# A change to a kernel

A Trainium2 kernel in raw Bass. Each change is traced through the code before it is run; then its result is given, and at the end why.

## The inputs

From the reference program:

~~~python
D_MODEL = 1024
BATCH = 1
SEQ = 256
DEPTH = 1
CHUNK = 64
Q_BLOCK = 128
MEM_LEN = 256
MEM_HEADS = 4
MEM_DIM = D_MODEL // MEM_HEADS
FOX_DIM = 64
FOX_W = D_MODEL // 4
FOX_HEADS = FOX_W // FOX_DIM
DIFF_QK_DIM = 32
DIFF_V_DIM = 2 * DIFF_QK_DIM
DIFF_W = D_MODEL // 4
DIFF_HEADS = DIFF_W // DIFF_V_DIM
HGRN_DIM = 128
HGRN_W = D_MODEL - FOX_W - DIFF_W
HGRN_HEADS = HGRN_W // HGRN_DIM
MIX_W = FOX_W + DIFF_W + HGRN_W
IN_SIZES = (FOX_W, FOX_W, FOX_W, FOX_HEADS, DIFF_W, DIFF_W, DIFF_W, HGRN_W, HGRN_W, HGRN_W, HGRN_W)
IN_W = sum(IN_SIZES)
N_EXPERTS = 16
N_GROUPS = 4
EXPERTS_PER_GROUP = N_EXPERTS // N_GROUPS
TOP_K = 2
EXPERT_FF = D_MODEL // 2
ALPHA = (2 * DEPTH) ** 0.25
BETA = (8 * DEPTH) ** -0.25
LN_EPS = 1e-5
DEPTH_2 = 2
HEAD_DIM = 64
N_SLOTS = D_MODEL // HEAD_DIM
A_HEADS = 8
A_LATENT = 128
IDX_HEADS = 8
IDX_DIM = 64
A_TOPK_MAX = 256
B_HEADS = 8
B_KV_HEADS = 2
B_WINDOW = 128
C_HEADS = 16
C_KV_HEADS = 2
CMP_BLOCK = 32
CMP_STRIDE = 16
SLC_BLOCK = 64
def setup_inputs(seed=0):
    out = dict(first_inputs(seed))
    for name, value in second_inputs(seed + 1).items():
        if name != "x":
            out[name + "_2"] = value
    return out
def setup_inputs(seed=0):
    import zlib
    import numpy as np
    out = dict(_drawn_inputs(seed))
    spreads = {}
    factors = {'lam_k2': 8.0,
     'diff_norm_g': 2.829,
     'hgrn_norm_g': 3.123,
     'ev_ckv_gain_2': 8.0,
     'ev_sinks_2': 64.0,
     'od_pe_k_2': 27.071,
     'od_pe_v_2': 4.287}
    for name, (base, spread) in spreads.items():
        noise = np.random.default_rng([zlib.crc32(name.encode()), seed]).standard_normal(out[name].shape)
        drawn = base * np.exp(spread * noise) if base else spread * noise
        out[name] = jnp.asarray(drawn.astype(out[name].dtype))
    for name, factor in factors.items():
        out[name] = (out[name] * factor).astype(out[name].dtype)
    return out
~~~

## The kernel

This version passes the check below. Parts that the changes do not touch are left out, as marked.

~~~python
import math
from contextlib import ExitStack
import numpy as np
import concourse.bass as bass
from concourse import mybir
ALU = mybir.AluOpType
ACT = mybir.ActivationFunctionType
AX = mybir.AxisListType
F32 = mybir.dt.float32
R32 = mybir.dt.float32r
P = 128
T = 256
TT = T // P
D = 1024
KT = D // P
COLS = 256
RING = 6
SLOT = KT * COLS
# ... lines 19 to 22 left out
NEG = -1e30
# ... lines 24 to 32 left out
N_CMP = 15
# ... lines 34 to 37 left out
def shape_constants():
    p = np.arange(P)
    q = np.arange(T)
    eye = np.eye(P)
    flip = np.eye(P)[::-1]
    tri = np.stack([(p[:, None] + P * t <= q[None, :]) for t in range(TT)], 1).reshape(P, -1)
    causal = np.stack([np.where(q[None, :] <= p[:, None] + P * t, 0.0, NEG) for t in range(TT)], 1).reshape(P, -1)
    chunk = np.stack([np.where(q[None, :] // 64 <= (p[:, None] + P * t) // 64, 0.0, NEG) for t in range(TT)],
                     1).reshape(P, -1)
    levels = []
    for b in LEVELS[1:]:
        s, t = p[:, None], p[None, :]
        levels.append((s // (2 * b) == t // (2 * b)) & (s % (2 * b) < b) & (t % (2 * b) >= b))
    levels.append(p[:, None] == p[None, :])
    levels = np.stack(levels, 1).reshape(P, -1)
    halves = (p[:, None] // 64 == p[None, :] // 64)
    ends = 16 * np.arange(N_CMP) + 31
# ... lines 55 to 61 stand in the diff
        at[name] = (off, a.shape[1])
        off += a.shape[1]
    wide = np.concatenate([np.asarray(a, np.float32) for _, a in parts], 1)
    def bucket(dist):
        n = np.maximum(dist, 1)
        log_b = 16 + (np.log(n / 16.0) / math.log(8.0) * 16).astype(np.int64)
        return np.where(dist < 16, np.maximum(dist, 0), np.minimum(log_b, BUCKETS - 1))
    def onehot(dist, ok):
        m = np.zeros((BUCKETS + 1, len(dist)))
        m[bucket(dist), np.arange(len(dist))] = ok
# ... lines 72 to 76 left out
    rows = np.stack([onehot(dist, dist >= 0), onehot(dist, (dist >= 0) & (dist < 128)), onehot(fwd, fwd >= 0)], 1)
# ... lines 78 to 82 left out
        self.slots, self.units, self.per = SLOTS // group, n_exp // group, ff // WIDE
# ... lines 84 to 105 left out
class Tally:
    def __init__(self, eng, sem):
        self.eng, self.sem, self.n = eng, sem, 0
    def did(self, ins):
        ins.then_inc(self.sem, 1)
        self.n += 1
    def wait(self):
        self.eng.wait_ge(self.sem, self.n)
def two_block_kernel(nc, I, out):
    ctx = ExitStack()
    with ctx:
# ... lines 117 to 123 left out
        def sem(name):
            return ctx.enter_context(nc.semaphore(name))
        ring, ring_r = sb_rounded("ring", [P, RING, SLOT])
        h, h_r = sb_rounded("h", [P, TT, D])
        hT, hT_r = sb_rounded("hT", [P, KT, T])
# ... lines 129 to 139 left out
        def const(name):
            o, n = CONST_AT[name]
            return cw[:, o:o + n]
        eye, flip, halves = const("eye"), const("flip"), const("halves")
        tri = const("tri").rearrange("p (a k) -> p a k", a=TT)
        causal = const("causal").rearrange("p (a k) -> p a k", a=TT)
# ... lines 146 to 151 stand in the diff
            o = small_used[0]
            small_used[0] += n
            assert small_used[0] <= 1500, small_used
            v = small[:, o:o + n]
            names = " ".join("abcd"[:len(shape)])
            return v if len(shape) == 1 else v.rearrange(f"p ({names}) -> p {names}",
                                                         **{c: s for c, s in zip("abcd", shape)})
        class Region:
            def __init__(self, start=0, memory=arena):
                self.at, self.memory = start, memory
            def get(self, *shape):
                n = int(np.prod(shape))
                v = self.memory[:, self.at:self.at + n]
                self.at += n
                assert self.at <= 15872, self.at
                names = " ".join("abcd"[:len(shape)])
                return v if len(shape) == 1 else v.rearrange(f"p ({names}) -> p {names}",
                                                             **{c: s for c, s in zip("abcd", shape)})
# ... lines 170 to 204 left out
        assert r.at + 4 * T <= 1536
# ... lines 206 to 209 left out
        ckv, cT, qlatT = r.get(TT, P), r.get(T), r.get(8, T)
        olatT = qlatT
        idx_act = r.get(2, TT, T)
        score = r.get(TT, T)
        work = r.get(TT, T)
# ... lines 215 to 228 stand in the diff
        wff = tiny(KT, FOX_H)
        foxb = tiny(FOX_H)
        lamv = tiny(4, 32)
        dng, hng = tiny(1), tiny(1)
        rw1, rb1, rw2 = tiny(KT, E1), tiny(E1), tiny(KT, E2)
        ckvg = tiny(P)
        sinks = tiny(8)
        peT = tiny(2, 32)
# ... lines 237 to 262 left out
        def pair(bank, w=T):
            return bank[:, 0:2 * w].rearrange("p (a b) -> p a b", a=2)
        x_in, mem_in, mem2_in = sem("x_in"), sem("mem_in"), sem("mem2_in")
        consts_in, params_in, table_in = sem("consts_in"), sem("params_in"), sem("table_in")
        gb_in = sem("gb_in")
        w_in = [sem(f"weights_in{i}") for i in range(RING)]
        out_stored = sem("out_stored")
        rows_out, rows_back = sem("bias_rows_out"), sem("bias_rows_back")
        set_up = sem("set_up")
        ln_done, normed_half = sem("ln_done"), sem("normed_half_ready")
        proj_ready, proj_saved = sem("proj_ready"), sem("proj_saved")
        res_ready, res_added = sem("res_ready"), sem("res_added")
        logits_ready, scored, max_ready = sem("logits_ready"), sem("scored"), sem("max_ready")
        exp_ready, probs_ready = sem("exp_ready"), sem("probs_ready")
        pt_ready, pt_saved, pv_done, o_saved = sem("pt_ready"), sem("pt_saved"), sem("pv_done"), sem("o_saved")
        dve_step, act_step, pool_step = sem("dve_step"), sem("act_step"), sem("pool_step")
        gu_ready, sg_ready, hid_ready = sem("gate_up_ready"), sem("silu_ready"), sem("hidden_ready")
        y_ready, y_added = sem("y_ready"), sem("y_added")
        to_act, from_act = sem("dve_to_act"), sem("act_to_dve")
        logf_ready = sem("log_forget_ready")
        squares_ready, y_normed = sem("squares_ready"), sem("y_normed")
        latents_ready, penalty_ready = sem("latents_ready"), sem("penalty_ready")
# ... lines 285 to 291 stand in the diff
        layers = {"moe1": Layer("moe1", ("w1", "w3", "w2"), 2, E1, FF1, False),
                  "moe2": Layer("moe2", ("moe_w_gate_2", "moe_w_up_2", "moe_w_down_2"), 1, E2, FF2, True)}
        for name, layer in layers.items():
            layer.q = {k: sem(f"{name}_{k}") for k in (
                "tokens_act", "tokens_dve", "picked", "gathered", "slots_act", "slots_dve", "high", "low_dve", "used",
                "silu", "hidden", "turned", "turned_act", "turned_dve", "marked", "marks_saved", "y_act", "y_dve", "scattered", "shifted",
                "added")}
            layer.q["w_in"] = [sem(f"{name}_weights_in{i}") for i in range(RING)]
        chosen_ready, counted = sem("experts_chosen"), sem("experts_counted")
        chunks = []
        freed = {}
        landed = [0] * RING
# ... lines 304 to 310 stand in the diff
            return c
        def wview(c, kt, w):
            return ring[:, c % RING, 0:kt * w].rearrange("p (a n) -> p a n", a=kt)
        def kxn(ap):
            return ap.rearrange("(a p) n -> p a n", p=P)
        units = []
        adds = []
        def unit(stage, kind, args, dest, func=ACT.Copy, scale=1.0):
            units.append((stage, kind, args, dest, func, scale))
# ... lines 320 to 326 stand in the diff
            return n[0], n[-1] + 1
        def add_span(stage):
            n = [i for i, u in enumerate(adds) if u[0] == stage]
            return n[0], n[-1] + 1
        def transposes(stage, src, dst, norm=None):
            for j in range(0, KT, 2):
                unit(stage, "tr", (src, j, norm), dst[:, j:j + 2, :])
        def project(stage, kind, x, src, dest, c0, n, func=ACT.Copy, scale=1.0, dstT=True):
            for j in range(n):
                c = chunk(kxn(src)[:, :, c0 + j * COLS:c0 + (j + 1) * COLS])
                d = dest[:, 2 * j:2 * j + 2, :] if kind == "T" else dest[:, :, j * COLS:(j + 1) * COLS]
                unit(stage, kind, (x, c, KT, COLS, 0, COLS), d, func, scale)
        def residual(stage, src, kt=KT):
# ... lines 340 to 356 left out
        def routed(name):
            layer = layers[name]
            layer.first = len(chunks)
            for i in range(RING):
                at = [m for m in layer.in_slot(i)][-1]
# ... lines 362 to 381 left out
        project("mix1", "T", hT, w, hqT, 1540, 2, func=ACT.Silu)
        project("mix1", "T", hT, w, hgT, 3076, 2, func=ACT.Silu)
# ... lines 384 to 387 left out
                 decay[:, 0, 2 * a:2 * a + 2, :])
        residual("out1", I["w_out"][0])
        transposes("ln1 transposed", h, hT, 1)
        project("mem1 queries", "T", hT, I["mem_wq"][0], mqT, 0, 4, scale=1.0 / 16)
        residual("mem1 out", I["mem_wo"][0])
# ... lines 393 to 398 stand in the diff
        for i in range(2):
            project(f"xa{i} keys", "T", memT, I["xa_w_k_2"][i], mkT, 0, 2)
            project(f"xa{i} values", "tok", memT, I["xa_w_v_2"][i], mv, 0, 2)
            for j in range(8 * i, 16):
                unit(f"bias tiles {i}", "flip", (j,), biasT[:, j, :])
            transposes(f"ln{3 * i + 3} transposed", h, hT, 3 * i + 3)
            if i == 0:
                w = I["ev_w_in_2"][0]
                c = chunk(kxn(w)[:, :, 512:640], w=128)
                unit("mix2", "tok", (hT, c, KT, 128, 0, 128), ckv)
                c = chunk(kxn(w)[:, :, 1152:1224], w=72)
# ... lines 410 to 414 left out
                project("mix2b", "T", hT, w, qaT, 0, 2)
                project("mix2b", "T", hT, w, qbT, 1224, 2, scale=0.125)
                c = chunk(kxn(w)[:, :, 1736:1992])
                unit("mix2b", "dup", (hT, c, KT, 256, 0, 2), kbT)
                unit("mix2b", "tok", (hT, c, KT, 256, 128, 128), vb)
                for j in (0, 4, 1, 5):
                    unit("latent queries", "uk", (j,), qlatT[:, j:j + 3:2, :], ACT.Copy, 0.125)
                unit("latent keys", "ctr", (), cT)
                for j in range(4):
                    unit("latent out", "uv", (j,), yT[:, j, :])
# ... lines 425 to 431 stand in the diff
                    unit("mix3", "dup", (hT, c, KT, 256, 0, 2), kd)
# ... lines 433 to 447 stand in the diff
                    adds.append(("compressed logits", None, par, None))
                for par in range(2):
                    unit("compressed probs", "pctr", (par,), pcT[:, par])
                residual("out3", I["od_w_out_2"][0])
            transposes(f"ln{3 * i + 4} transposed", h, hT, 3 * i + 4)
            project(f"xa{i} queries", "T", hT, I["xa_w_q_2"][i], mqT, 0, 2, scale=128.0 ** -0.5)
            residual(f"xa{i} out", I["xa_w_o_2"][i], 4)
            transposes(f"ln{3 * i + 5} transposed", h, hT, 3 * i + 5)
# ... lines 456 to 463 left out
        def attention(stage, items):
            m0, g0 = len(maps), len(groups)
            for members, dest in items:
                for n, mp in enumerate(members):
                    base = mp.setdefault("base", 0)
# ... lines 469 to 474 left out
        def half(j):
            return slice(64 * (j % 2), 64 * (j % 2) + 64)
# ... lines 477 to 479 left out
        def diff_map(j, c):
            rows = slice(32 * (2 * (j % 2) + c), 32 * (2 * (j % 2) + c) + 32)
# ... lines 482 to 499 left out
        def nsa_maps(j):
            g = j // 8
            out = []
            for branch, (k, v) in enumerate(((ksT, vs), (kwT, vw))):
                out.append(dict(qk=[(qcT[half(j), j // 2, :], k[half(j), g, :])], mask=bias_of(j),
                                coef=g3[:, :, 3 * j + 1 + branch], v=v[:, :, 64 * g:64 * g + 64], base=64 * (j % 2),
                                compressed=j if branch == 0 else None))
            return out
        attention("mix3", [(nsa_maps(2 * a) + nsa_maps(2 * a + 1), yT[:, a, :]) for a in range(8)])
        attention("xa1", [([dict(mp) for mp in members], dest) for members, dest in cross])
        def saved(stage):
            return span(stage)[1]
# ... lines 512 to 526 left out
        def crowded_rounds(eng, layer, one_round):
            at = list(layers).index(layer.name)
# ... lines 529 to 537 left out
        @block.sync
        def _(sp):
            sp.dma_start(h[:], I["x"][0].rearrange("(t p) d -> p t d", p=P)).then_inc(x_in, 16)
            sp.dma_start(mem_tok, I["mem"][0].rearrange("(t p) d -> p t d", p=P)).then_inc(mem_in, 16)
            def load(c):
# ... lines 543 to 550 stand in the diff
                        wu.rearrange("e (a p) (c n) -> e c p a n", p=P, n=COLS),
                        wd.rearrange("e (c f p) n -> e c p f n", p=P, f=2))
            def load_part(w, e, c, part, slot, landed_):
                kt = KT if part < 2 else 2
                sp.dma_start(ring[:, slot, :].rearrange("p (a n) -> p a n", a=kt),
                             w[bass.ds(e, 1), bass.ds(c, 1)].rearrange("e c p a n -> p (e c a) n"))\
                    .then_inc(landed_[slot], 16)
            def load_dense(first, steps, before, views):
                def step(c, par, g, peeled):
                    for part, w in enumerate(views):
                        if peeled:
                            sp.wait_ge(*freed[first + 3 * par + part - RING])
                        elif part < 2:
                            sp.wait_ge(gu_ready, g * 2 - 2)
                        else:
                            sp.wait_ge(y_ready, g * 4 - 4)
# ... lines 567 to 582 left out
            def load_round(layer, views, r):
                def load(u, s, n, i, where):
                    e, part, slot = u * layer.group + i % layer.group, i // layer.group, (layer.first + i) % RING
                    first_use = where == "first" and i < RING or layer.group == 1 and where == "second" and i >= 4
                    if not first_use:
                        d, j = layer.before({"first": 0, "second": 1, "last": "last"}.get(where), i)
                        prev = "first" if where == "first" or where == "second" and d < 0 else "in"
                        sp.wait_ge(layer.q["used"], layer.nth(layer.every, r, n + d, j, prev))
                    elif isinstance(r, int) and r == 0:
                        sp.wait_ge(*freed[layer.first + i % RING - RING])
# ... lines 593 to 599 left out
                def unit(u, begin, end):
                    for s in range(layer.per):
                        n = u * layer.per + s
                        where = "in"
                        if begin:
                            where = {0: "first", 1: "second"}.get(s, "in")
                        elif layer.per == 1 and u == 1:
                            where = "second"
                        for i in range(4 * layer.group):
                            load(u, s, n, i, where)
                        if not (begin and s == 0):
                            down(u if s else u - 1, (s - 1) % layer.per, n, where)
# ... lines 612 to 614 left out
                if not (isinstance(r, int) and r == 0):
                    sp.wait_ge(layer.q["used"], r * (layer.n * len(layer.every)))
                experts_loop(nc.sync.Fori, layer, unit)
                down(layer.units - 1, layer.per - 1, layer.n, "last")
            def load_routed(layer):
                views = routed_views(layer)
                load_round(layer, views, 0)
                sp.wait_ge(counted, 1 if layer.name == "moe1" else 2)
                def again(r):
                    load_round(layer, views, r)
                    sp.wait_ge(layer.q["added"], layer.adds(r, layer.units, 0))
                crowded_rounds(nc.sync, layer, again)
            at = 0
            for name in ("moe1", "dense", "moe2"):
# ... lines 629 to 631 left out
                if name == "dense":
                    _, steps, before = phases["dense"]
                    load_dense(first, steps, before, expert_views(*(I[x] for x in (
                        "ff_w_gate_2", "ff_w_up_2", "ff_w_down_2"))))
                    at = first + 3 * steps
                    continue
                load_routed(layers[name])
                at = first + RING
            assert at == len(chunks)
            sp.wait_ge(ln_done, 10)
            sp.dma_start(out[0].rearrange("(t p) d -> p t d", p=P), h[:]).then_inc(out_stored, 16)
            sp.wait_ge(out_stored, 16)
        @block.gpsimd
        def _(pool):
# ... lines 646 to 687 left out
            pool.wait_ge(proj_saved, saved("bias rows"))
# ... lines 689 to 712 left out
            first, steps, _ = phases["dense"]
# ... lines 714 to 741 left out
        def _(pe):
            mm = nc.tensor.matmul
            def weights(c):
                pe.wait_ge(w_in[c % RING], ready_at[c])
                _, kt, w = chunks[c]
                return wview(c, kt, w)
            def parts(first, par, part):
# ... lines 749 to 755 left out
            def emit(u):
                stage, kind, args, dest, _, _ = units[u]
                bank = B[2 + u % 2]
                if u >= 2:
                    pe.wait_ge(proj_saved, u - 1)
                if kind == "T":
                    x, c, kt, w, _, _ = args
                    wt = weights(c)
# ... lines 764 to 767 left out
                elif kind == "tok":
                    x, c, kt, w, c0, n = args
                    wt = weights(c) if c is not None else {"mix1": wff, "router1": rw1, "router2": rw2}[stage]
# ... lines 771 to 774 left out
                elif kind == "dup":
                    x, c, kt, w, c0, groups_ = args
                    wt = weights(c)
# ... lines 778 to 808 left out
                elif kind == "sumsq":
                    lhs, sq, _ = args
# ... lines 811 to 816 left out
                elif kind == "idx":
                    j = args[0]
                    for t in range(TT):
                        last = mm(bank[:, T * t:T * t + T], qiT[half(j), j // 2, P * t:P * t + P], kiT[half(j), :],
                                  start=True, stop=True)
                elif kind == "uv":
                    for a in range(2):
                        last = mm(bank[64 * a:64 * a + 64, 0:T], wuv[:, 2 * args[0] + a, :],
                                  olatT[:, 2 * args[0] + a, :], start=True, stop=True)
                elif kind == "cb":
                    for t in range(TT):
                        for n in range(N_CMP):
                            o = 255 + P * t - 16 * n - 31
# ... lines 830 to 845 stand in the diff
                            last = mm(bank[64 * b:64 * b + 64, 32 * g:32 * g + 32], w2kv[:, 0, :], geluT[:, 0, g, :],
                                      start=True, stop=True)
                elif kind == "vc":
                    for g in range(2):
                        for b in range(4):
                            last = mm(bank[32 * b:32 * b + 32, 64 * g:64 * g + 64], geluT[:, 1, g, :], w2kv[:, 1, :],
                                      start=True, stop=True)
                last.then_inc(proj_ready, 1)
            def run(stage):
                for u in range(*span(stage)):
                    emit(u)
            def add(stage, kt=KT):
                for a in range(*add_span(stage)):
                    _, c, kt, j = adds[a]
# ... lines 860 to 862 left out
                    wt = weights(c)
# ... lines 864 to 890 left out
            def values(m):
# ... lines 892 to 896 left out
                base, width = mp["base"], mp["v"].shape[2]
                first = mp["first"]
                if mp.get("compressed") is not None:
                    j = mp["compressed"]
                    rows = slice(32 * (j // 2 % 4), 32 * (j // 2 % 4) + N_CMP)
# ... lines 902 to 911 left out
            def attend(stage):
                m0, m1, _, _ = map_span[stage]
# ... lines 914 to 956 left out
            def expert_steps(name):
# ... lines 958 to 972 left out
                def down(i, par):
# ... lines 974 to 977 left out
                    for j in range(4):
                        t, c = j // 2, j % 2
                        pe.wait_ge(y_added, i * 8 + (4 * s + j + 1))
                        for f in range(2):
                            n, rows, cols = (2 * s + f) % 4, slice(P * t, P * t + P), slice(512 * c, 512 * c + 512)
# ... lines 983 to 990 left out
            def routed_round(layer, r):
                q, per, units_, group = layer.q, layer.per, layer.units, layer.group
                steps_done, units_done = r * layer.n, r * units_
                def rows(g):
                    return slice(layer.slots * g, layer.slots * g + layer.slots)
                def chunk(n, i, where):
                    slot = (layer.first + i) % RING
                    if not layer.split:
                        pe.wait_ge(q["w_in"][slot], layer.nth(layer.in_slot(i), r, n, i, where) * 16)
                        return (ring[:, slot],)
                    pe.wait_ge(q["low_dve"], layer.nth(layer.every, r, n, i, where))
                    return w_hi[slot], ring_r[:, slot]
# ... lines 1003 to 1036 left out
                def turn(n):
                    pe.wait_ge(q["hidden"], steps_done + n)
                    for f in range(4):
                        ins = nc.tensor.transpose(Z[0][:, P * f:P * f + P], hidden_tok[:, P * f:P * f + P], eye)
                    ins.then_inc(q["turned"], 1)
# ... lines 1042 to 1072 left out
                def unit(u, begin, end):
                    for s in range(per):
                        step(u, s, begin, end)
# ... lines 1076 to 1133 left out
            pe.wait_ge(proj_saved, saved("mem1 transposed"))
# ... lines 1135 to 1140 left out
            pe.wait_ge(proj_saved, saved("ln0 transposed"))
# ... lines 1142 to 1145 left out
            pe.wait_ge(proj_saved, saved("forget sums"))
# ... lines 1147 to 1149 left out
            run("mean squares")
            pe.wait_ge(y_normed, 2)
            add("out1")
            run("ln1 transposed")
            pe.wait_ge(proj_saved, saved("ln1 transposed"))
            run("mem1 queries")
            pe.wait_ge(proj_saved, saved("mem1 queries"))
            attend("mem1")
            add("mem1 out")
# ... lines 1159 to 1164 stand in the diff
            routed_layer(layers["moe1"])
            pe.wait_ge(mem2_in, 16)
            run("mem2 transposed")
            pe.wait_ge(proj_saved, saved("mem2 transposed"))
            for i in range(2):
                run(f"xa{i} keys")
                run(f"xa{i} values")
                pe.wait_ge(rows_back, 32 + 16 * i)
                run(f"bias tiles {i}")
                run(f"ln{3 * i + 3} transposed")
                pe.wait_ge(proj_saved, saved(f"ln{3 * i + 3} transposed"))
                if i == 0:
                    run("mix2")
                    pe.wait_ge(proj_saved, saved("mix2"))
                    run("indexer")
                    run("mix2b")
                    pe.wait_ge(proj_saved, saved("mix2b"))
                    run("latent queries")
                    pe.wait_ge(latents_ready, 1)
                    run("latent keys")
                    pe.wait_ge(proj_saved, saved("latent keys"))
                    attend("mix2")
                    run("latent out")
                    pe.wait_ge(proj_saved, saved("latent out"))
# ... lines 1189 to 1201 stand in the diff
                        a = add_span("compressed logits")[0] + par
                        pe.wait_ge(res_added, a - 3)
                        for t in range(TT):
                            for jj in range(8):
                                j = 2 * jj + par
                                o = 256 * t + 32 * jj
                                last = mm(F[a % 4][:, o:o + N_CMP], qcT[half(j), j // 2, P * t:P * t + P],
                                          kcT[half(j), j // 8, 0:N_CMP], start=True, stop=True)
                        last.then_inc(res_ready, 1)
                    pe.wait_ge(cmp_ready, 1)
                    run("compressed probs")
                    pe.wait_ge(proj_saved, saved("compressed probs"))
# ... lines 1214 to 1216 left out
                pe.wait_ge(proj_saved, saved(f"ln{3 * i + 4} transposed"))
                run(f"xa{i} queries")
                pe.wait_ge(proj_saved, saved(f"xa{i} queries"))
# ... lines 1220 to 1222 left out
                pe.wait_ge(proj_saved, saved(f"ln{3 * i + 5} transposed"))
# ... lines 1224 to 1232 left out
        def _(act):
# ... lines 1234 to 1244 left out
            def save(stage):
                for u in range(*span(stage)):
                    _, kind, args, dest, func, scale = units[u]
                    bank = B[2 + u % 2]
                    act.wait_ge(proj_ready, u + 1)
                    if kind == "tr" and args[2] is not None:
                        for j in range(2):
                            col = slice(args[1] + j, args[1] + j + 1)
                            ins = ap_(dest[:, j, :], bank[:, T * j:T * j + T], ACT.Identity,
                                      bias=bias_T[:, args[2], col], scale=gain_T[:, args[2], col])
                    elif kind in ("T", "tr", "pctr", "uk"):
                        ins = ap_(dest, pair(bank), func, scale=scale)
                    elif kind == "tok":
                        ins = ap_(dest, pair(bank, args[5]), func, scale=scale)
                    elif kind == "dup":
                        ins = ap_(dest, pair(bank) if args[5] == 2 else bank[:, 0:T], func, scale=scale)
                    elif kind in ("ctr", "uv"):
                        ins = ap_(dest, bank[:, 0:T], func)
                    elif kind == "idx":
                        if args[0] >= 2:
                            act.wait_ge(idx_used, args[0] - 1)
                        ins = ap_(dest, pair(bank), func, scale=scale)
                    elif kind == "row":
                        ins = ap_(dest, bank[0:16, :], func)
                    elif kind == "flip":
                        ins = ap_(dest, bank[:, 0:BIAS_W], func)
                    elif kind == "cum":
                        ins = ap_(dest, pair(bank, args[1]), func, scale=scale)
                    elif kind == "sumsq":
                        step.did(ap_(dest, pair(bank), ACT.Ln, bias=eps, scale=args[2]))
                        step.wait()
                        ins = ap_(dest, dest, ACT.Exp, scale=-0.5)
                    elif kind == "cb":
                        for par in range(2):
                            for t in range(TT):
# ... lines 1280 to 1287 stand in the diff
                    elif kind == "vc":
                        ins = ap_(dest, bank[:, 0:128].rearrange("p (a b) -> p a b", a=2), func)
                    ins.then_inc(proj_saved, 1)
            def exps(m):
                mp, s = maps[m], m % NS
                act.wait_ge(max_ready, m + 1)
                if "sink" in mp:
                    j = mp["sink"]
                    ap_(esink[:, s], nmx[:, s], ACT.Exp, bias=sinks[:, j:j + 1])
                for t in range(TT):
                    ins = ap_(S[:, s, t], S[:, s, t], ACT.Exp, bias=nmx[:, s, t:t + 1], accum_out=ssum[:, s, t:t + 1])
# ... lines 1299 to 1304 left out
            def save_group(g):
                last, dest = groups[g]
# ... lines 1307 to 1309 left out
                ap_(dest, src, ACT.Copy).then_inc(o_saved, 1)
            def attend(stage):
                m0, m1, _, _ = map_span[stage]
# ... lines 1313 to 1319 left out
            def expert_steps(name):
# ... lines 1321 to 1330 left out
                act.wait_ge(proj_saved, saved("ln5 transposed"))
                for a in range(2):
                    cut = slice(4 * a, 4 * a + 4)
                    ap_(x_hi[:, cut].bitcast(R32), hT[:, cut], ACT.Copy).then_inc(tokens_hi, 1)
# ... lines 1335 to 1338 left out
            def dense_high(i, par, part):
                c = phases["dense"][0] + 3 * par + part
                act.wait_ge(w_in[c % RING], i * 16 + ready_at[c])
# ... lines 1342 to 1347 left out
            def routed_round(layer, r):
# ... lines 1349 to 1353 left out
                def high(n, i, where="in"):
                    slot = (layer.first + i) % RING
                    act.wait_ge(q["w_in"][slot], layer.nth(layer.in_slot(i), r, n, i, where) * 16)
                    ap_(w_hi[slot].bitcast(R32), ring[:, slot], ACT.Copy).then_inc(q["high"], 1)
# ... lines 1358 to 1361 left out
                def turned(n):
                    act.wait_ge(q["turned"], steps_done + n)
# ... lines 1364 to 1376 left out
                def unit(u, begin, end):
                    for s in range(per):
                        step(u, s, begin and s == 0, end and s == per - 1, end)
# ... lines 1380 to 1441 left out
            save("mean squares")
            root()
            save("ln1 transposed")
            save("mem1 queries")
            attend("mem1")
            root()
# ... lines 1448 to 1453 stand in the diff
            root()
            save("mem2 transposed")
            for i in range(2):
                if i == 1:
                    root()
                save(f"xa{i} keys")
                save(f"xa{i} values")
                save(f"bias tiles {i}")
                save(f"ln{3 * i + 3} transposed")
                if i == 0:
                    save("mix2")
                    request()
                    answer(ap_(cstd, css, ACT.Sqrt))
                    save("indexer")
                    save("mix2b")
                    save("latent queries")
                    save("latent keys")
                    attend("mix2")
# ... lines 1472 to 1481 stand in the diff
                    answer(ap_(pc, pc, ACT.Exp))
                    save("compressed probs")
                    attend("mix3")
                root()
                save(f"ln{3 * i + 4} transposed")
                save(f"xa{i} queries")
# ... lines 1488 to 1506 left out
        def _(dve):
# ... lines 1508 to 1523 left out
            def layer_norm(src=None, counted=True, last=False):
# ... lines 1525 to 1545 left out
                if not last:
                    dve.wait_ge(proj_saved, saved(f"ln{n} transposed"))
# ... lines 1548 to 1556 left out
            def add(stage, alpha):
                for a in range(*add_span(stage)):
# ... lines 1559 to 1561 left out
                    V.scalar_tensor_tensor(out=hs, in0=hs, scalar=alpha, in1=pair(F[a % 4]), op0=ALU.mult,
                                           op1=ALU.add).then_inc(res_added, 1)
# ... lines 1564 to 1602 left out
            def attend(stage):
                m0, m1, _, _ = map_span[stage]
# ... lines 1605 to 1609 left out
            def chosen(src, groups_, n, k, lower, rank, sel):
                shape = [P, groups_, n, n]
# ... lines 1612 to 1624 left out
            def place(sel, gates, n_exp, n):
# ... lines 1626 to 1630 left out
                dve.wait_ge(proj_saved, saved(f"count{n}"))
# ... lines 1632 to 1641 left out
            def route1():
# ... lines 1643 to 1646 left out
                dve.wait_ge(proj_saved, saved("router1"))
# ... lines 1648 to 1661 left out
            def route2():
# ... lines 1663 to 1667 left out
                dve.wait_ge(proj_saved, saved("router2"))
# ... lines 1669 to 1688 left out
            def expert_steps(name, alpha):
                first, steps, before = phases[name]
                do(V.tensor_scalar(h[:], h[:], alpha, None, ALU.mult))
                def hidden(i, par, more):
# ... lines 1693 to 1704 left out
                def gather(i, par):
                    s = before + par
                    for j in range(4):
# ... lines 1708 to 1711 left out
                        V.scalar_tensor_tensor(out=hs, in0=B[j][:, :], scalar=1.0, in1=hs, op0=ALU.mult,
                                               op1=ALU.add).then_inc(y_added, 1)
# ... lines 1714 to 1718 left out
            def routed_round(layer, r):
                q, per, units_, group = layer.q, layer.per, layer.units, layer.group
                steps_done, units_done = r * layer.n, r * units_
                iota = const("iota")
# ... lines 1723 to 1725 left out
                def make_pick(u):
# ... lines 1727 to 1732 left out
                    V.tensor_copy(gate_cols[:, buf, :, 0:group], route_gate[:, :, bass.ds(e, group)]).then_inc(q["picked"], 1)
# ... lines 1734 to 1738 left out
                def turned(n):
# ... lines 1740 to 1752 left out
                def hidden(n, where):
                    dve.wait_ge(q["silu"], steps_done + n + 1)
                    dve.wait_ge(q["used"], layer.nth(layer.every, r, n, 4 * group - 1, where))
                    V.tensor_tensor(hidden_tok, hidden_sg, U[:, :], ALU.mult).then_inc(q["hidden"], 1)
# ... lines 1757 to 1765 left out
                def scattered(u):
                    for k, (t, c) in enumerate(((0, 0), (0, 1), (1, 0), (1, 1))):
# ... lines 1768 to 1770 left out
                        V.tensor_tensor(part, part, Z[(1 + k) % 4][:, :], ALU.add).then_inc(q["added"], 1)
                def unit(u, begin, end):
                    for s in range(per):
                        step(u, s, begin, end)
# ... lines 1775 to 1805 left out
                if not (isinstance(r, int) and r == 0):
                    V.tensor_scalar(route_slot, route_slot, -1.0 * layer.slots, None, ALU.add).then_inc(q["shifted"], 1)
# ... lines 1808 to 1846 left out
            dve.wait_ge(proj_saved, saved("mix1"))
# ... lines 1848 to 1862 left out
            dve.wait_ge(proj_saved, saved("forget sums"))
# ... lines 1864 to 1895 left out
            dve.wait_ge(proj_saved, saved("mean squares"))
# ... lines 1897 to 1908 left out
            for i in range(2):
                if i == 0:
                    dve.wait_ge(proj_saved, saved("mix2"))
# ... lines 1912 to 1921 left out
                    for j in range(8):
                        dve.wait_ge(proj_saved, span("indexer")[0] + j + 1)
# ... lines 1924 to 1937 left out
                        do(ins)
                    do(V.tensor_scalar(work, work, TAKEN / 2, NEG, ALU.is_gt, ALU.mult))
                    attend("mix2")
                    add("out2", ALPHA2)
                else:
# ... lines 1943 to 1956 stand in the diff
                        dve.wait_ge(res_ready, a + 1)
                        V.tensor_tensor(pc[:, 16 * par:16 * par + 16, 0:N_CMP],
                                        F[a % 4][:, :].rearrange("p (a n) -> p a n", n=32)[:, :, 0:N_CMP],
                                        bcmp[:, par].rearrange("p t j n -> p (t j) n")[:, :, 0:N_CMP],
                                        ALU.add).then_inc(res_added, 1)
                    dve.wait_ge(res_added, add_span("compressed logits")[1])
                    pn = pc[:, :, 0:N_CMP]
                    do(V.tensor_reduce(cmx, pn, AX.X, ALU.max, negate=True))
                    ask(V.tensor_tensor(pn, pn, cmx.unsqueeze(2).broadcast_to([P, 32, N_CMP]), ALU.add))
                    answer()
                    do(V.tensor_reduce(csum, pn, AX.X, ALU.add))
# ... lines 1968 to 1978 left out
                    ins.then_inc(cmp_ready, 1)
# ... lines 1980 to 1992 left out
                else:
                    dve.wait_ge(proj_saved, saved("ln5 transposed"))
# ... lines 1995 to 2000 left out
        self.tensor, self.at = tensor, at
    def get(self, n):
        self.at += n
        assert self.at <= 400
        return self.tensor[:, self.at - n:self.at]
def kernel(**inputs):
# ... lines 2007 to 2009 left out
    arrays, args = {}, {}
    named = dict(inputs)
    named["const_wide"], named["const_rows"] = CONST_WIDE, CONST_ROWS
    for name, a in named.items():
        a = np.ascontiguousarray(a)
        arrays[f"in_{name}_dram"] = a
        args[name] = nc.dram_tensor(f"in_{name}_dram", a.shape, mybir.dt.from_np(a.dtype), kind="ExternalInput").ap()
# ... lines 2017 to 2020 left out
~~~

## The check

Each version is built for the chip and then run in the instruction-level simulator with its race detector on. The run must end, and the outputs must be finite and agree with the reference within bounds. A version can fail by a data race, a semaphore race, a deadlock, NaN or inf, wrong values, a read of memory that it has not written, or a refusal by the build. The simulator fills memory that was never written with NaN and refuses most reads of bytes that still belong to an earlier tile.

## Change 1, to the kernel above

~~~diff
--- before.py
+++ after.py
@@ -55,7 +55,12 @@
     valid = np.stack([(p[:, None] + P * t >= ends[None, :]) for t in range(TT)], 1).reshape(P, -1)
     lower = lambda n: np.broadcast_to((np.arange(n)[None, :] < np.arange(n)[:, None]).reshape(1, -1), (P, n * n))
     iota = np.broadcast_to(np.arange(SLOTS)[None, :], (P, SLOTS))
-    parts = [("iota", iota), ("eye", eye), ("flip", flip), ("tri", tri), ("causal", causal), ("chunk", chunk), ("levels", levels),
+    joined = np.zeros((P, 2, N_CMP))
+    for base in (0, 64):
+        for n in range(N_CMP):
+            joined[[base + n, base + 16], 0, n] = 1
+            joined[[base + n + 1, base + 17], 1, n] = 1
+    parts = [("joined", joined.reshape(P, -1)), ("iota", iota), ("eye", eye), ("flip", flip), ("tri", tri), ("causal", causal), ("chunk", chunk), ("levels", levels),
              ("halves", halves), ("valid", valid), ("lower4", lower(4)), ("lower8", lower(8))]
     at, off = {}, 0
     for name, a in parts:
@@ -146,6 +151,8 @@
         chunkmask = const("chunk").rearrange("p (a k) -> p a k", a=TT)
         levelmask = const("levels").rearrange("p (a k) -> p a k", a=len(LEVELS))
         valid = const("valid").rearrange("p (t n) -> p t n", t=TT)
+        bcmp = const("levels")[:, 0:512].rearrange("p (r t j n) -> p r t j n", r=2, t=TT, j=8)
+        joined = const("joined").rearrange("p (h n) -> p h n", h=2)
         small_used = [0]
         def tiny(*shape):
             n = int(np.prod(shape))
@@ -215,14 +222,12 @@
         assert r.at <= 15872 - 16 * BIAS_W, r.at
         r = Region()
         qcT = r.get(8, T)
-        kvcT = r.get(2, T)
+        kvcT = r.get(2, T + 32)
         ksT, vs, kwT, vw = r.get(2, T), r.get(TT, P), r.get(2, T), r.get(TT, P)
         Pc = r.get(2, TT, 8, 32)
-        bcmp = r.get(2, TT, 8, 16)
         pcT = r.get(2, 2, T)
         geluT = r.get(2, 2, 32)
-        windows = r.get(2, 32, N_CMP)
-        gelu_tok = r.get(2, 2, P)
+        cmp_parts = r.get(2, 256)
         kcT = r.get(2, 32)
         vc4 = r.get(2, 64)
         assert r.at <= 15872 - 16 * BIAS_W, r.at
@@ -285,7 +290,7 @@
         dense_hi, dense_lo = sem("dense_high"), sem("dense_low")
         dense_hi_down, dense_lo_down = sem("dense_high_down"), sem("dense_low_down")
         tokens_hi, tokens_lo, hid_parted = sem("tokens_high"), sem("tokens_low"), sem("hidden_parted")
-        windows_ready, cmp_ready = sem("windows_ready"), sem("compressed_probs_ready")
+        tokens_ready, cmp_ready = sem("compressed_tokens_ready"), sem("compressed_probs_ready")
         idx_used = sem("indexer_product_used")
         hg_arg, hg_exp, hg_w = sem("level_argument"), sem("level_decay"), sem("level_operands")
         hg_scores, hg_masked, hg_pv = sem("level_scores"), sem("level_masked"), sem("level_pv")
@@ -304,7 +309,7 @@
         ready_at = {}
         def chunk(src, kt=KT, w=COLS):
             c = len(chunks)
-            pieces = src if isinstance(src, list) else [(0, P, src)]
+            pieces = src if isinstance(src, list) else [(0, P, 0, src)]
             chunks.append((pieces, kt, w))
             landed[c % RING] += 16 * len(pieces)
             ready_at[c] = landed[c % RING]
@@ -320,7 +325,7 @@
             if kind in ("T", "tok", "dup") and args[1] is not None:
                 freed[args[1]] = (proj_ready, len(units))
             if kind == "hidden":
-                for c in args[2]:
+                for c in args[1]:
                     freed[c] = (proj_ready, len(units))
         def span(stage):
             n = [i for i, u in enumerate(units) if u[0] == stage]
@@ -393,6 +398,7 @@
         transposes("ln2 transposed", h, hT, 2)
         route_in = route[:, 0:TT * E1].rearrange("p (a b) -> p a b", a=TT)
         unit("router1", "tok", (hT, None, KT, E1, 0, E1), route_in, ACT.Sigmoid)
+        unit("compressed bias", "cb", (), bcmp)
         unit("count1", "cum", (route_gate[:, :, 0:E1], E1), route_count)
         routed("moe1")
         transposes("mem2 transposed", mem_tok, memT)
@@ -425,7 +431,7 @@
                 residual("out2", I["ev_w_out_2"][0])
             else:
                 w = I["od_w_in_2"][0]
-                project("mix3", "T", hT, w, kvcT, 1024, 1)
+                project("mix3", "T", hT, w, kvcT[:, :, 0:T], 1024, 1)
                 project("mix3", "T", hT, w, qcT, 0, 4, scale=0.125)
                 for c0, kd, vd in ((1280, ksT, vs), (1536, kwT, vw)):
                     c = chunk(kxn(w)[:, :, c0:c0 + 256])
@@ -433,15 +439,12 @@
                     unit("mix3", "tok", (hT, c, KT, 256, 128, 128), vd)
                 c = chunk(kxn(w)[:, :, 1792:1840], w=48)
                 unit("mix3", "tok", (hT, c, KT, 48, 0, 48), g3, ACT.Sigmoid)
-                unit("compressed bias", "cb", (), bcmp)
                 for br, name in enumerate(("od_w1_k_2", "od_w1_v_2")):
                     v = I[name][0].rearrange("(j d) c -> d j c", d=64)
-                    cs = [chunk([(0, 64, v[:, 16 * a:16 * a + 16, :]), (64, 64, v[:, 16 * a:16 * a + 16, :])], 16, 128)
-                          for a in range(2)]
-                    for g in range(2):
-                        unit("compress hidden", "hidden", (br, g, cs), gelu_tok[0:N_CMP, br, g, :],
-                             ACT.Gelu_apprx_tanh)
-                unit("compress turned", "gtr", (), geluT[:, :, :, 0:N_CMP])
+                    cs = [chunk([(row, 64, 1024 * k, v[:, 16 * k + 8 * a:16 * k + 8 * a + 8, :]) for row in (0, 64)
+                                 for k in range(2)], 16, 128) for a in range(2)]
+                    unit("compress parts", "hidden", (br, cs), cmp_parts[:, br])
+                unit("compress joined", "join", (), geluT[:, :, :, 0:N_CMP], ACT.Gelu_apprx_tanh)
                 unit("compress out", "kc", (), kcT)
                 unit("compress out", "vc", (), vc4)
                 for par in range(2):
@@ -543,8 +546,9 @@
                 pieces, kt, w = chunks[c]
                 if c >= RING:
                     sp.wait_ge(*freed[c - RING])
-                for row, n, src in pieces:
-                    sp.dma_start(ring[row:row + n, c % RING, 0:kt * w].rearrange("p (a n) -> p a n", a=kt),
+                for row, n, at, src in pieces:
+                    _, a, w = src.shape
+                    sp.dma_start(ring[row:row + n, c % RING, at:at + a * w].rearrange("p (a n) -> p a n", a=a),
                                  src).then_inc(w_in[c % RING], 16)
             def expert_views(wg, wu, wd):
                 return (wg.rearrange("e (a p) (c n) -> e c p a n", p=P, n=COLS),
@@ -830,16 +834,19 @@
                             last = mm(bank[:, 16 * (N_CMP * t + n):16 * (N_CMP * t + n) + 16], ohot[:, 2, o:o + P],
                                       tab[:], start=True, stop=True)
                 elif kind == "hidden":
-                    br, g, cs = args
-                    rows = slice(64 * g, 64 * g + 64)
-                    for j in range(32):
-                        wt = weights(cs[j // 16]) if j % 16 == 0 else wt
-                        last = mm(bank[0:N_CMP, 0:P], windows[rows, br, j, :], wt[rows, j % 16, :], start=(j == 0),
-                                  stop=(j == 31))
-                elif kind == "gtr":
+                    br, cs = args
+                    out = bank[:, 0:256].rearrange("p (h c) -> p h c", h=2)
+                    for j in range(16):
+                        wt = weights(cs[j // 8]).rearrange("p (h j) c -> p h j c", h=2) if j % 8 == 0 else wt
+                        for g in range(2):
+                            last = mm(out[64 * g:64 * g + 18], kvcT[half(g), br, j:T + 32:16], wt[half(g), :, j % 8, :],
+                                      start=(j == 0), stop=(j == 15))
+                elif kind == "join":
                     for g in range(4):
-                        last = nc.tensor.transpose(bank[:, 32 * g:32 * g + N_CMP], gelu_tok[0:N_CMP, g // 2, g % 2, :],
-                                                   eye[0:N_CMP, 0:N_CMP])
+                        rows = slice(64 * (g % 2), 64 * (g % 2) + 18)
+                        for k in range(2):
+                            last = mm(bank[:, 32 * g:32 * g + N_CMP], cmp_parts[rows, g // 2, P * k:P * k + P],
+                                      joined[rows, k, :], start=(k == 0), stop=(k == 1))
                 elif kind == "kc":
                     for g in range(2):
                         for b in range(2):
@@ -1159,6 +1166,7 @@
             run("ln2 transposed")
             pe.wait_ge(proj_saved, saved("ln2 transposed"))
             run("router1")
+            run("compressed bias")
             pe.wait_ge(chosen_ready, 1)
             run("count1")
             pe.wait_ge(counted, 1)
@@ -1189,13 +1197,12 @@
                     add("out2")
                 else:
                     run("mix3")
-                    run("compressed bias")
                     pe.wait_ge(proj_saved, saved("mix3"))
-                    pe.wait_ge(windows_ready, 1)
-                    run("compress hidden")
-                    pe.wait_ge(proj_saved, saved("compress hidden"))
-                    run("compress turned")
-                    pe.wait_ge(proj_saved, saved("compress turned"))
+                    pe.wait_ge(tokens_ready, 1)
+                    run("compress parts")
+                    pe.wait_ge(proj_saved, saved("compress parts"))
+                    run("compress joined")
+                    pe.wait_ge(proj_saved, saved("compress joined"))
                     run("compress out")
                     pe.wait_ge(proj_saved, saved("compress out"))
                     for par in range(2):
@@ -1280,8 +1287,9 @@
                                 src = bank[:, 240 * t:240 * t + 240].rearrange("p (n j r) -> p r j n", r=2, j=8)[:, par]
                                 ins = ap_(bcmp[:, par, t, :, 0:N_CMP], src, func)
                     elif kind == "hidden":
-                        ins = ap_(dest, bank[0:N_CMP, 0:P], func)
-                    elif kind == "gtr":
+                        for base in (0, 64):
+                            ins = ap_(dest[base:base + 18], bank[base:base + 18, 0:256], func)
+                    elif kind == "join":
                         ins = ap_(dest, bank[:, 0:P].rearrange("p (a b c) -> p a b c", a=2, b=2)[:, :, :, 0:N_CMP], func)
                     elif kind == "kc":
                         ins = ap_(dest, bank[:, 0:64].rearrange("p (a b) -> p a b", a=2), func)
@@ -1448,6 +1456,7 @@
             save("ln2 transposed")
             save("router1")
             part_tokens(layers["moe1"], ALPHA1)
+            save("compressed bias")
             save("count1")
             act.wait_ge(counted, 1)
             routed_layer(layers["moe1"])
@@ -1472,10 +1481,9 @@
                     save("latent out")
                 else:
                     save("mix3")
-                    save("compressed bias")
-                    act.wait_ge(windows_ready, 1)
-                    save("compress hidden")
-                    save("compress turned")
+                    act.wait_ge(tokens_ready, 1)
+                    save("compress parts")
+                    save("compress joined")
                     save("compress out")
                     request()
                     pc = Pc.rearrange("p r t j n -> p (r t j) n")[:, :, 0:N_CMP]
@@ -1943,14 +1951,9 @@
                     dve.wait_ge(proj_saved, saved("mix3"))
                     V.memset(Pc, 0.0)
                     V.memset(geluT, 0.0)
-                    for br in range(2):
-                        kv = kvcT[:, br]
-                        tokens = bass.AP(tensor=kv.tensor, offset=kv.offset, ap=[list(kv.ap[0]), [1, 32], [16, N_CMP]])
-                        ins = V.tensor_tensor(windows[:, br], tokens, peT[:, br].unsqueeze(2).broadcast_to([P, 32, N_CMP]),
-                                              ALU.add)
-                    ins.then_inc(windows_ready, 1)
-                    dve.wait_ge(windows_ready, 1)
-                    dve.wait_ge(proj_saved, saved("compressed bias"))
+                    ins = V.tensor_copy(kvcT[:, :, T:T + 32], peT)
+                    ins.then_inc(tokens_ready, 1)
+                    dve.wait_ge(tokens_ready, 1)
                     pc = Pc.rearrange("p r t j n -> p (r t j) n")
                     for par in range(2):
                         a = add_span("compressed logits")[0] + par
~~~

### Trace

1. The hunks in order:
- Constants: a new part `joined` [128, 30] at the head of `parts`.
- Views: `bcmp` becomes 512 columns of `levels`; `joined` is viewed as [P, 2, 15].
- Region: `kvcT` is 2 x 288, `cmp_parts` is 2 x 256; `windows`, `gelu_tok` and the old `bcmp` go.
- Semaphore: `windows_ready` becomes `tokens_ready`.
- `chunk`: pieces gain a column offset. `freed` for `hidden` reads `args[1]`.
- Units: "compressed bias" stands after "router1"; mix3 writes `kvcT[:, :, 0:T]`; two `hidden` units instead of four; `gtr` becomes `join`.
- SP load: `at` and the source shape set the ring slice.
- PE: new `hidden` and `join` bodies in B[2]/B[3]; run order changed in two places.
- ACT: new saves, same order changes.
- DVE: one copy of `peT` replaces two adds.

2. Space. The mix3 region loses 512 + 960 + 512 = 1984 columns and gains 64 + 512 = 576, so both asserts still have room. The constant grows by 30 fp32, 120 bytes, which is small. The allocation lines of `cw` are left out.

3. Is `levels` dead when ACT overwrites it? It is the mask of the HGRN levels. The `cb` save waits `proj_ready` of its unit, which PE issues after `pe.wait_ge(y_normed, 2)`, "out1", "mem1" and "ln2 transposed". The mixer has ended by then. The view needs 2*2*8*16 = 512 columns, four levels; the length of `LEVELS` is left out. Only n = 0..14 is written and DVE reads `[:, :, 0:N_CMP]`, so the leftover column 15 is never used.

4. Does the moved unit keep one order everywhere? The unit list has router1, compressed bias, count1. PE runs the same three, and ACT saves them in that order with `part_tokens` between. With cb as unit u, PE waits `proj_saved >= u-1`; count1 waits `>= u`. No wait needs a later unit. DVE's dropped wait for "compressed bias" is covered by `saved("mix3")`, a larger value of the same semaphore. `ohot` and `tab` are read earlier than before; their loads and first wait are in left-out lines, so nothing is concluded from them.

5. Chunks. `v` is [64, 32, 128]. For a=0, k=0: j 0..7 at column 0; k=1: j 16..23 at column 1024. For a=1: 8..15 and 24..31. Each piece is 8*128 = 1024 columns and the slot holds 2048. Four DMAs add 64 to `w_in`, and `landed` adds 16*4 = 64. For an ordinary `(0, P, 0, src)` with src [128, 8, 256] the slice is 0:2048, as before. `args` is `(br, cs)`, so `args[1]` is `cs`, and both chunks are freed by the one unit that reads them.

6. `hidden` shapes. `kvcT[half(g), br, j:288:16]`: j=0 gives 0..272, 18 entries; j=7 gives 7..279, 18; j=15 gives 15..287, 18. The weights view `(h j)` with h=2 gives [64, 2, 128] at `j % 8`; for j=9 that is chunk 1, entry 1, original j 9 and 25. Output is 18 partitions from 64g, 256 columns, 1 KiB of a bank. Groups g=0 and g=1 are open at once in one bank. Does the second start clear the first? The Trainium skill's PSUM page puts the cleared region at bank x written quadrants: quadrant 0 for g=0, quadrant 2 for g=1. They do not meet.

7. Values. The copy puts `peT` at 256..287, so row 16 holds positions 0..15 and row 17 positions 16..31. Window n needs row n with h=0, row n+1 with h=1, row 16 with h=0 and row 17 with h=1. `joined[[base + n, base + 16], 0, n]` and `[[base + n + 1, base + 17], 1, n]` select exactly these; n=14 reaches row 15, the last token row. Gelu follows the full sum. The arithmetic closes.

8. First writes. `kvcT[:, :, 0:T]` is written by ACT in mix3, and the tail by DVE after `saved("mix3")`. PE waits both. The `geluT` memset precedes the copy that signals `tokens_ready` on DVE, and ACT waits it. `cmp_parts` rows 0..17 and 64..81 are saved for both branches, and `join` reads just those rows after `saved("compress parts")`. ACT's two saves carry one increment on the second; ACT is a strict FIFO queue.

9. `join`, by hand. g=0: rows 0..17, bank columns 0..14, k=0 then k=1. g=1: rows 64..81, columns 32..46. g=2: rows 0..17, columns 64..78. g=3: rows 64..81, columns 96..110. All have M=128, so every quadrant of the one bank is written. The groups run one after another, so a start clears only bits of finished sums. Are these matmuls serialized in the array? The K rows of g=0 lie in row group 0, those of g=1 in row group 2. The Trainium skill's TensorE page says matmuls in different row groups run concurrently, about 4 ns apart. Its PSUM page says different row tiles may not access one bank at the same time, that software must order them, and that such writes into one bank x quadrant raised a collision at four or more fp32 columns. Here there are 15 columns, and between `g=0, k=1` and `g=1, k=0` stands no wait at all.

10. Do the printed lines elsewhere avoid this? "compressed logits" sorts heads by `par`, so each bank sees one half only. "uk" takes `qlatT[:, j:j + 3:2, :]` for j in (0, 4, 1, 5), two heads of equal parity per bank. The old `hidden` gave each g its own unit and bank, and the old `gtr` read only `gelu_tok[0:N_CMP...]` at row 0. So the separation existed and `join` drops it. `hidden` also mixes row tiles in one bank, though in quadrants 0 and 2. That is milder by the measured rule and still against the quoted guide.

11. Order of "compress out": `kc` and `vc` read `geluT` after `saved("compress joined")`. `kc` and `vc` contract over all 128 rows, so they have no row-tile question.

12. Weighing. Counts, chunk offsets, semaphore values, shapes and arithmetic all close. One fault remains: PE writes from row groups 0 and 64 into the same bank, first in `hidden` on different quadrants and then in `join` on the same quadrants, with nothing ordering them. The forecast is a PSUM bank conflict in the compression step. The doubt is whether the simulator models row tiles as concurrent; if it does not, the version should run and give right values.

Verdict before the run: it fails with a data race (chance of passing: 46 in 100).

### Result

The version failed with a data race.

~~~text
PsumBankConflict: PSUM bank conflict (core 0): PE WRITE(psB2) and the earlier PE WRITE(psB2) both use PSUM bank 6, partitions 0-31, and nothing orders them: the earlier instruction is PE instruction #4087 and engine PE is only synchronized with PE instructions through #4085. PSUM collision: two Tensor Engine matmuls from different row tiles (stationary operands at SBUF partitions 0 and 64, tiling mode 32x128) write the same PSUM bank quadrant (partitions 0-127 and 0-127) without ordering. The PE array runs different row tiles of one tiling mode concurrently; on trn2 this is NRT error 1004 (PSUM_COLLISION) at 4 or more fp32 columns per matmul and silently wrong sums at 1-2 columns.
Prior Instruction I-7473 :  PE Matmult out=[dt.float32@psB2_set:[[512, 128], [1, 15]]] in=[dt.float32@cw_set+15:[[3212, 18], [1, 15]], dt.float32@arena_set+6464:[[15872, 18], [1, 128]]] start_tensor_calc=False stop_tensor_calc=True tile_size=(32, 128) tile_position=(0, 0) 
Current Instruction I-7474 :  PE Matmult out=[dt.float32@psB2_set+32:[[512, 128], [1, 15]]] in=[dt.float32@cw_set+205568:[[3212, 18], [1, 15]], dt.float32@arena_set+1022144:[[15872, 18], [1, 128]]] start_tensor_calc=True stop_tensor_calc=False tile_size=(32, 128) tile_position=(64, 0) 
~~~

## Trying a fix

Step 9 found it: stationary partitions 0 and 64 meet in `psB2`, instruction #4087 and its successor unordered. Different banks cure this; splitting `join` into one unit per half provides them through `u % 2`. `hidden`, questioned in step 10, uses disjoint quadrants and stays.

~~~diff
--- before.py
+++ after.py
@@ -445,5 +445,6 @@
                                  for k in range(2)], 16, 128) for a in range(2)]
                     unit("compress parts", "hidden", (br, cs), cmp_parts[:, br])
-                unit("compress joined", "join", (), geluT[:, :, :, 0:N_CMP], ACT.Gelu_apprx_tanh)
+                for g in range(2):
+                    unit("compress joined", "join", (g,), geluT[:, :, g, 0:N_CMP], ACT.Gelu_apprx_tanh)
                 unit("compress out", "kc", (), kcT)
                 unit("compress out", "vc", (), vc4)
@@ -843,8 +844,8 @@
                                       start=(j == 0), stop=(j == 15))
                 elif kind == "join":
-                    for g in range(4):
-                        rows = slice(64 * (g % 2), 64 * (g % 2) + 18)
+                    rows = slice(64 * args[0], 64 * args[0] + 18)
+                    for br in range(2):
                         for k in range(2):
-                            last = mm(bank[:, 32 * g:32 * g + N_CMP], cmp_parts[rows, g // 2, P * k:P * k + P],
+                            last = mm(bank[:, 32 * br:32 * br + N_CMP], cmp_parts[rows, br, P * k:P * k + P],
                                       joined[rows, k, :], start=(k == 0), stop=(k == 1))
                 elif kind == "kc":
@@ -1291,5 +1292,5 @@
                             ins = ap_(dest[base:base + 18], bank[base:base + 18, 0:256], func)
                     elif kind == "join":
-                        ins = ap_(dest, bank[:, 0:P].rearrange("p (a b c) -> p a b c", a=2, b=2)[:, :, :, 0:N_CMP], func)
+                        ins = ap_(dest, bank[:, 0:64].rearrange("p (a c) -> p a c", a=2)[:, :, 0:N_CMP], func)
                     elif kind == "kc":
                         ins = ap_(dest, bank[:, 0:64].rearrange("p (a b) -> p a b", a=2), func)
~~~

Each `join` unit now uses one row tile, and the two units alternate banks; the next user of either bank follows `saved("compress joined")`. Each save reads columns 0..14 and 32..46 for its own `geluT[:, :, g]`. The extra unit raises later counts by one, which `span` recomputes, and flips later bank parity. A left-out line that relies on that parity, or wrong values hidden behind the stop, is the remaining risk; both seem small. Chance of passing: 86 in 100.

The patched version passed the check.

The pass confirms the cause and the cure: each `join` unit stays on one row tile, and its neighbour writes the other bank. At the `join` units PE is held for nothing new: the added unit emits its own `pe.wait_ge(proj_saved, u - 1)`, but `saved("compress parts")` already covers the `u - 1` count of both units. The price is one more unit and a second ACT save. The flip in bank parity did no harm here. Whether `hidden` is safe is not settled beyond the checker's rule, and the patched version was not run on a chip.

## Why change 1 failed

The deciding rule is in the message and in the Trainium skill's PSUM page: unordered writes from different row tiles of one tiling mode to one bank and quadrant collide. Queue order on PE does not count as order between such row tiles. Before the change, `gtr` read `gelu_tok` from partition 0 alone, so its four transposes shared one row tile. At 15 fp32 columns, the page and the message give error 1004.

The trace in hindsight. The forecast was right, and step 9 decided it by naming `g=0, k=1` against `g=1, k=0`; the same slip would recur between g=1 and g=2, and between g=2 and g=3. The result settles step 12's doubt: the simulator does model row tiles as concurrent. Step 12's "row groups 0 and 64" are the start partitions of row groups 0 and 2, which step 9 names rightly. Step 12 also counted `hidden` into the fault. That unit stands unchanged in the patched version, in quadrants 0 and 2, and the checker accepts it. AWS's guide words the rule per bank, while the collisions were measured per quadrant, so the pass does not settle the chip. Steps 3 and 4 leaned on left-out lines (`LEVELS`, `ohot`, `tab`) and said so.

To carry over. When small matmuls are packed into one PSUM bank, list each one's operand start partition and output quadrants; two different row tiles of one tiling mode on the same bank and quadrant need a wait or an explicit drain between them, separate banks or, by the checker's rule, separate quadrants.
